# A change to a kernel

A Trainium2 kernel in Tile. Each change is traced through the code before it is run; then its result is given, and at the end why.

## The inputs

From the reference program:

~~~python
D_MODEL = 1024
BATCH = 1
SEQ = 1024
DEPTH = 2
CHUNK = 64
Q_BLOCK = 128
MLA_HEADS = 8
MLA_NOPE = 64
MLA_ROPE = 32
MLA_V = 64
Q_LORA = 384
KV_LORA = 256
ROPE_THETA = 10000.0
SB_HEADS = 8
SB_DIM = 64
C_HEADS = 16
C_DIM = 64
LEFT_CHUNKS = 8
BAND = (LEFT_CHUNKS + 1) * CHUNK
REL_CLIP = 256
D_FF = -(-8 * D_MODEL // (3 * 256)) * 256
EVEN_IN = Q_LORA + KV_LORA + MLA_ROPE + 3 * SB_HEADS * SB_DIM
MIX_EVEN = MLA_HEADS * MLA_V + SB_HEADS * SB_DIM
MIX_ODD = C_HEADS * C_DIM
N_EVEN = (DEPTH + 1) // 2
N_ODD = DEPTH // 2
RMS_EPS = 1e-6
kernel_name = "hybrid_mla_stickbreak_chunkband_encoder"
_drawn_inputs = setup_inputs
def setup_inputs(seed: int = 0) -> dict:
    key = jax.random.key(seed)
    ks = jax.random.split(key, 17)
    f32 = jnp.float32
    def nrm(k, shape, fan_in):
        return jax.random.normal(k, shape, f32) * (fan_in ** -0.5)
    def gain(k, shape):
        return 1.0 + 0.05 * jax.random.normal(k, shape, f32)
    return {
        "x": jax.random.normal(ks[0], (BATCH, SEQ, D_MODEL), f32),
        "ev_w_in": nrm(ks[1], (N_EVEN, D_MODEL, EVEN_IN), D_MODEL),
        "ev_g_cq": gain(ks[2], (N_EVEN, Q_LORA)),
        "ev_w_uq": nrm(ks[3], (N_EVEN, Q_LORA, MLA_HEADS * (MLA_NOPE + MLA_ROPE)), Q_LORA),
        "ev_g_ckv": gain(ks[4], (N_EVEN, KV_LORA)),
        "ev_w_ukv": nrm(ks[5], (N_EVEN, KV_LORA, MLA_HEADS * (MLA_NOPE + MLA_V)), KV_LORA),
        "ev_w_out": nrm(ks[6], (N_EVEN, MIX_EVEN, D_MODEL), MIX_EVEN),
        "od_w_qkv": nrm(ks[7], (N_ODD, D_MODEL, 3 * MIX_ODD), D_MODEL),
        "od_rel_bias": 0.1 * jax.random.normal(ks[8], (N_ODD, C_HEADS, 2 * REL_CLIP + 1), f32),
        "od_w_out": nrm(ks[9], (N_ODD, MIX_ODD, D_MODEL), MIX_ODD),
        "g_mix": gain(ks[10], (DEPTH, D_MODEL)),
        "g_ffn": gain(ks[11], (DEPTH, D_MODEL)),
        "w_gate": nrm(ks[12], (DEPTH, D_MODEL, D_FF), D_MODEL),
        "w_up": nrm(ks[13], (DEPTH, D_MODEL, D_FF), D_MODEL),
        "w_down": nrm(ks[14], (DEPTH, D_FF, D_MODEL), D_FF),
        "g_final": gain(ks[15], (D_MODEL,)),
    }
def setup_inputs(seed=0):
    import zlib
    import numpy as np
    out = dict(_drawn_inputs(seed))
    spreads = {}
    factors = {'ev_g_cq': 8.0, 'ev_g_ckv': 8.0, 'od_rel_bias': 31.517, 'g_ffn': 5.368}
    for name, (base, spread) in spreads.items():
        noise = np.random.default_rng([zlib.crc32(name.encode()), seed]).standard_normal(out[name].shape)
        drawn = base * np.exp(spread * noise) if base else spread * noise
        out[name] = __import__('jax').numpy.asarray(drawn.astype(out[name].dtype))
    for name, factor in factors.items():
        out[name] = (out[name] * factor).astype(out[name].dtype)
    return out
~~~

## The kernel

This version passes the check below. Parts that the changes do not touch are left out, as marked.

~~~python
# ... lines 1 to 3 stand in the diff
import concourse.tile as tile
from concourse import mybir
from concourse._compat import with_exitstack
F32 = mybir.dt.float32
F32R = mybir.dt.float32r
AF = mybir.ActivationFunctionType
ALU = mybir.AluOpType
AX = mybir.AxisListType
P = 128
S = 1024
D = 1024
KD = D // P
HALF = 512
FT = 22
GROUPS = [3, 3, 3, 2]
NEG = -(2.0 ** 100)
ZMAX = 88.0
MM_US = 0.216
HEAP = 60
LOADS = 4
AHEAD = 2
LAG = 2
# ... lines 26 to 32 stand in the diff
        self.u = [([], []), ([], [])]
        self.acc = [None, None]
        self.r = [None, None]
        self.rc = [None, None]
        self.ops = {x: [] for x in ("11", "21", "22", "t1", "t2", "t3", "t4")}
class Weight:
    def __init__(self, parts, per=HALF):
        self.parts, self.per = parts, per
    def at(self, c, n):
# ... lines 42 to 101 stand in the diff
        self.n = 0
        pool = lambda name, bufs, **k: ctx.enter_context(tc.tile_pool(name=name, bufs=bufs, **k))
        self.cp = pool("consts", 1)
        self.wp = pool("weights", 1)
        self.hp = pool("heap", HEAP)
        self.lp = pool("loads", LOADS)
        self.sp = pool("small", 4)
        self.ps = pool("psum", 1, space=bass.MemoryType.PSUM)
        self.dp = pool("spill", 1, space=bass.MemoryType.DRAM)
        self.pending = []
    def nm(self, s):
        self.n += 1
        return f"{s}{self.n}"
    @contextmanager
    def phase(self, name, temps):
        with self.tc.tile_pool(name=name, bufs=1) as self.tp:
            self.temps = temps
            yield
    def unit(self, dt=F32, shape=(P, HALF)):
        return self.hp.tile(list(shape), dt, tag="u", name=self.nm("u"))
    def load(self, src):
        t = self.lp.tile([P, HALF], F32, tag="ld", name=self.nm("ld"))
        self.nc.sync.dma_start(t, src)
        return t
    def tmp(self, role, dt=F32, shape=None):
        bufs, cols = self.temps[role]
        if shape is None:
            shape = (P, 2, HALF) if cols == 1024 else (P, cols)
        return self.tp.tile(list(shape), dt, tag=role, bufs=bufs, name=self.nm(role))
    def bank(self):
        return self.ps.tile([P, HALF], F32, tag="mm", bufs=2, name=self.nm("mm"))
    def banks(self):
        return self.ps.tile([P, 2, HALF], F32, tag="z", bufs=2, name=self.nm("z"))
    def out_bank(self):
        return self.ps.tile([P, HALF], F32, tag="o", bufs=2, name=self.nm("o"))
    def load_consts(self):
# ... lines 138 to 147 left out
        raw = self.tmp("f")
        nc.gpsimd.affine_select(out=raw[:, 0:P], in_=self.ones, pattern=[[-1, P]], compare_op=ALU.is_ge,
                                fill=0.0, base=0, channel_multiplier=1)
        nc.vector.memset(raw[:, P:2 * P], 1.0)
        nc.vector.memset(raw[:, 2 * P:], 0.0)
        self.masks = cp.tile([P, HALF], F32R, name="masks")
        nc.vector.tensor_copy(self.masks, raw)
        self.tri, self.carry_ones = self.masks[:, 0:P], self.masks[:, P:2 * P]
        self.zeros = self.masks[:, 2 * P:3 * P]
        self.negblk = cp.tile([4, 4], F32, name="negblk")
# ... lines 158 to 163 stand in the diff
        if eng[0] == "a":
            self.nc.scalar.copy(hi, src)
        else:
            self.eng(eng).tensor_copy(hi, src)
    def rest(self, eng, lo, src, hi):
        self.eng(eng).tensor_tensor(lo, src, hi.bitcast(F32), ALU.subtract)
    def split(self, src, hi, lo, eng_hi="act", eng_lo="pool"):
        self.round_to(eng_hi, hi, src)
        self.rest(eng_lo, lo, src, hi)
    def wtile(self, t, part, dt):
        if t:
            return self.tmp("v" + part, dt)
        return self.wp.tile([P, HALF], dt, tag="w" + part, bufs=4, name=self.nm("w" + part))
    def weight(self, src, n=1024, eng_hi="act", eng_lo="pool", into=None):
        parts = []
        for c in range(0, n, HALF):
            w = min(HALF, n - c)
            raw = self.wtile(0, "r", F32)
            hi, lo = into[c // HALF] if into else (self.wtile(0, "h", F32R), self.wtile(0, "l", F32R))
            self.nc.sync.dma_start(raw[:, :w], src[:, c:c + w])
            self.split(raw[:, :w], hi[:, :w], lo[:, :w], eng_hi, eng_lo)
            parts.append((hi, lo))
        return Weight(parts)
    def mm3(self, out, wh, wl, xh, xl, first, last, onto=False):
        mm = self.nc.tensor.matmul
        mm(out, wh, xh, start=first, stop=False, skip_group_check=onto)
        mm(out, wh, xl, start=False, stop=False, skip_group_check=onto)
        mm(out, wl, xh, start=False, stop=last, skip_group_check=onto)
    def dense(self, out, w, x, ks, m=P):
        for i, k in enumerate(ks):
            self.mm3(out, *w.at(k * m, m), x[0][k], x[1][k], i == 0, i == len(ks) - 1)
            yield 3 * MM_US
    def now(self, gen):
        for _ in gen:
            pass
    def square_sum(self, acc, t, eng="dve"):
        n = t.shape[-1]
        if acc is None:
            acc = self.unit()[:, :n]
# ... lines 203 to 210 left out
    def rstd(self, acc, dim, ps=None):
        nc = self.nc
        n = acc.shape[-1]
        ps = (self.out_bank() if ps is None else ps)[:, :n]
        nc.tensor.matmul(ps, self.ones, acc, start=True, stop=True)
        v, l, r = (self.unit()[:, :n] for _ in range(3))
        nc.scalar.activation(l, ps, AF.Ln, bias=self.eps, scale=1.0 / dim)
        nc.vector.tensor_scalar(v, ps, -0.5 / dim, -0.5e-6, ALU.mult, ALU.add)
        nc.scalar.activation(r, l, AF.Exp, scale=-0.5)
        nc.vector.tensor_tensor(v, v, r, ALU.mult)
        nc.vector.tensor_tensor(v, v, r, ALU.mult)
        nc.vector.scalar_tensor_tensor(r, v, 1.5, r, ALU.add, ALU.mult)
        return r
    def feed(self, s, hf, t, gi, eng="dve"):
        g = self.g[:, gi:gi + 1]
        hi, lo = self.unit(F32R), self.unit(F32R)
        self.nc.scalar.activation(hi, t, AF.Identity, scale=g)
# ... lines 228 to 230 left out
        s.acc[hf] = self.square_sum(s.acc[hf], t, eng)
    def close(self, s, hf, dim=D, columns=False):
        ps = self.out_bank()
# ... lines 234 to 245 left out
    def start(self, vts, proj):
# ... lines 247 to 252 left out
        def token_values(hf, k):
# ... lines 254 to 262 left out
            wh, wl = vw[k // 4].at(k % 4 * 256, 256)
            for r in range(4):
                ts = slice(r * P, (r + 1) * P)
                self.mm3(psv[hf][:, r // 2, r % 2 * 256:r % 2 * 256 + 256], s.u[hf][0][k][:, ts],
                         s.u[hf][1][k][:, ts], wh, wl, k == 0 and r % 2 == 0, k == KD - 1 and r % 2 == 1)
        def query_key(hf, k):
            if k == 0:
                psq[hf] = [self.bank(), self.bank()]
            for i in range(2):
                self.mm3(psq[hf][i], *qk[i].at(k * P, P), s.u[hf][0][k], s.u[hf][1][k], k == 0, k == KD - 1)
        def root(hf):
            pss[hf] = self.out_bank()
            s.r[hf] = self.rstd(s.acc[hf], D, pss[hf])
        def put(hf):
            for i in range(2):
                self.sb_put(i, psq[hf][i], s.r[hf], proj)
            self.columns(s, hf, pss[hf])
            for b in range(2):
                self.put_values(s, psv[hf][:, b, :], 4 * hf + 2 * b, 256, vts)
        events = [(8 * hf + k, token_values, hf, k) for hf in range(2) for k in range(KD)]
        events += [(8 * hf + k + (2.1, 4.1)[hf], query_key, hf, k) for hf in range(2) for k in range(KD)]
        events += [(7.9, root, 0), (10.2, put, 0), (15.2, root, 1), (99, put, 1)]
        for _, f, *args in sorted(events, key=lambda e: e[0]):
            f(*args)
        return s
    def spill(self, name):
        return [[self.dp.tile([P, HALF], F32, name=f"{name}{h}_{k}") for k in range(KD)] for h in range(2)]
    def out_loads(self, o_row, last, parts):
        for k in range(KD):
            if k != last:
                t, hi, lo = self.load(o_row[k]), self.unit(F32R), self.unit(F32R)
# ... lines 294 to 460 stand in the diff
            for m in range(KD):
                while hold and len(held) < min(m + 3, KD):
# ... lines 463 to 468 stand in the diff
            st.pop(0)()
            if st:
                keep.append(st)
        stages[0]()
        if len(stages) > 1:
            keep.append(list(stages[1:]))
        self.pending = keep
    def flush(self):
        while self.pending:
            keep = []
            for st in self.pending:
                st.pop(0)()
                if st:
                    keep.append(st)
            self.pending = keep
    def weave(self, attn, total, fill, cost):
        done = spent = 0.0
        for w in attn:
            done += w
            while spent < cost * done / total:
                got = next(fill, None)
                if got is None:
                    break
                spent += got
        for _ in fill:
            pass
    def values(self, wsrc, s, kper, nk, ng, vts, hfs):
# ... lines 496 to 500 left out
        for b0 in range(4 * hfs[0], 4 * hfs[-1] + 4, per):
            ps = self.bank()
            for b in range(per):
                hf, r = divmod(b0 + b, 4)
                ts = slice(r * P, (r + 1) * P)
                for k in range(nk):
                    wh, wl = ws[k // kper].at(k % kper * ncol, ncol)
# ... lines 508 to 530 left out
    def sb_put(self, i, ps, r, out):
# ... lines 532 to 537 left out
        up, down = slice(0, 64), slice(64, 128)
# ... lines 539 to 554 left out
        for hf in range(2):
# ... lines 556 to 559 left out
    def sb_step(self, p, hf, j, proj, vt, st, o_d):
# ... lines 561 to 564 left out
        ks = slice(r * P, (r + 1) * P)
        diag = kh == hf
        top = j == 4 * hf + 3
        c0 = r * P if diag else 0
        cs = slice(c0, HALF)
# ... lines 570 to 634 left out
        for hf in range(2):
# ... lines 636 to 642 left out
        self.cs, self.kc = [], []
        w = self.weight(a["w_c"][5], eng_lo="dve")
        for hf in range(2):
# ... lines 646 to 667 left out
        for hf in hfs:
# ... lines 669 to 682 left out
        for hf in hfs:
# ... lines 684 to 691 left out
    def mla_project(self, p, cq, ckv, out, role="c", hfs=(0, 1)):
# ... lines 693 to 708 left out
        qs, ks = proj
# ... lines 710 to 766 left out
        qs, ks = proj
# ... lines 768 to 814 left out
    def band_max(self, hf, proj, tq):
        nc = self.nc
        qs, ks = proj
        m2 = self.sp.tile([P, 2, 4, 2], F32, tag="m2", name=self.nm("m2"))
        for r in range(4):
            i = 4 * hf + r
            for kh in range(hf + 1):
                b0 = max(i - 4, 4 * kh)
                b1 = min(i, 4 * kh + 3)
                n = (b1 - b0 + 1) * P
                k0 = (b0 - 4 * kh) * P
# ... lines 826 to 837 left out
    def band_attend(self, p, hf, proj, tk, vt, o_d):
        nc = self.nc
        mm = nc.tensor.matmul
        qs, ks = proj
        st = {}
        order = [0, 1, 2, 3] if hf == 0 else [3, 4, 5, 6, 7, 2, 1, 0]
        for n, j in enumerate(order):
            kh, r = divmod(j, 4)
            bs = slice(r * P, (r + 1) * P)
            i0, i1 = max(j, 4 * hf), min(j + 4, 4 * hf + 3)
            cs = slice((i0 - 4 * hf) * P, (i1 - 4 * hf + 1) * P)
            xs = slice((i0 - j) * P, (i1 - j + 1) * P)
            def scores(ex, kh=kh, bs=bs, cs=cs, xs=xs):
# ... lines 851 to 854 left out
                nc.vector.tensor_tensor(ex[:, :, cs], z[:, :, cs], tk[:, :, xs], ALU.add)
                nc.scalar.activation(ex[:, :, cs], ex[:, :, cs], AF.Exp)
            self.soft_step(LAG, scores, cs, st, vt, j, n == 0, n == len(order) - 1, (o_d[hf], p, p == 7))
            yield 1.0 - 0.25 * (3 - i1 + i0)
    def with_max(self, steps, maxes, skip, every=1):
        for n, w in enumerate(steps):
            if n >= skip and (n - skip) % every == 0:
                next(maxes, None)
            yield w
        for _ in maxes:
            pass
    def chain(self, *gens):
        for g in gens:
            yield from g
    def free(self, gen):
        for _ in gen:
            yield 0.0
    def ending(self, gen):
        yield from gen
        self.flush()
    def mixer0(self, h_d):
        nc, a = self.nc, self.a
# ... lines 877 to 883 stand in the diff
            proj = ([[], []], [[], []], [])
            u = self.start(vts[0:2], proj)
            vgen = lambda w, g, hf: self.values(w, u, 4, KD, 1, vts[2 * g:2 * g + 2], hf)
            raw = [[[], []], [[], []]]
            cq, ckv = Stream(), Stream()
            va = [[] for _ in range(4)]
            mla = ([[], []], [[], []])
            def prepare():
                yield from self.mla_latent([0, 1, 2], u, raw)
                yield from self.with_max(self.mla_latent([3, 4], u, raw), self.mla_norm(0, raw, cq), 0, 4)
                for hf in range(2):
                    nc.vector.tensor_tensor(self.cs[hf], self.cs[hf], cq.r[hf], ALU.mult)
                queries = self.chain(*[self.mla_query(e, cq, mla[0][e], "f", (0, 1)) for e in range(2)])
                yield from self.with_max(queries, self.mla_norm(1, raw, ckv), 2, 2)
                yield from self.values([a["w_uv"][0]], ckv, 2, 2, 2, va, [0, 1])
                yield from self.mla_keys(0, ckv, mla[1], "f", (0, 1))
                yield from self.free(self.mla_max(0, mla))
            for p in range(4):
                nxt = ([[], []], [[], []], [])
# ... lines 903 to 911 left out
                proj = nxt
            for p in range(4):
                nxt = ([[], []], [[], []])
                first, second = (self.mla_attend(p, hf, mla, va[p], o_d) for hf in range(2))
                top = lambda hf: self.mla_max(hf, mla)
                if p < 3:
                    att = self.chain(self.with_max(first, top(1), 0), self.with_max(second, self.mla_max(0, nxt), 4))
                    fill, cost = self.mla_project(p + 1, cq, ckv, nxt), 13.0
                    if p == 2:
                        fill, cost = self.mla_project(3, cq, ckv, nxt, "c", [0]), 8.0
                    self.weave(att, 7.0, fill, cost)
                else:
                    o_p = [[None] * KD, [None] * KD]
                    first = self.with_max(first, self.out_loads(o_d[0], 3, o_p[0]), 0)
                    second = self.with_max(second, self.out_loads(o_d[1], 3, o_p[1]), 0)
                    fill = self.chain(self.mla_project(3, cq, ckv, mla, "c", [1]), self.free(top(1)))
                    self.weave(self.ending(first), 2.5, fill, 4.0)
                    o_p[0][3] = o_d[0][3]
# ... lines 930 to 943 stand in the diff
                                             vts[2 * g:2 * g + 2], hf)
            self.now(vgen(0, [0, 1]))
            new = lambda: ([[], []], [[], []])
            proj = new()
            self.now(self.band_project(0, u, proj))
            tq, tk = self.band_bias(0, "bias_q"), self.band_bias(0, "bias_k")
            self.now(self.band_max(0, proj, tq))
            for p in range(8):
                nxt, fill, cost, tqn, tkn = new(), iter(()), 0.0, None, None
                if p < 6:
                    fill = self.chain(self.band_project(p + 1, u, nxt), vgen(p // 2 + 1, [p % 2]))
                    cost = 28.0
                elif p == 6:
                    fill, cost = self.band_project(7, u, nxt, [0]), 16.0
                def late(p=p, nxt=nxt):
                    nonlocal tqn, tkn
                    tqn, tkn = self.band_bias(p + 1, "bias_q"), self.band_bias(p + 1, "bias_k")
                    yield from self.band_max(0, nxt, tqn)
                first, second = (self.band_attend(p, hf, proj, tk, vts[p], o_d) for hf in range(2))
                top = self.band_max(1, proj, tq)
                if p < 7:
                    self.weave(self.chain(self.with_max(first, top, 1), self.with_max(second, late(), 4)), 6.8,
                               fill, cost)
                else:
                    o_p = [[None] * KD, [None] * KD]
                    first = self.with_max(first, self.out_loads(o_d[0], 7, o_p[0]), 0)
                    second = self.with_max(second, self.out_loads(o_d[1], 7, o_p[1]), 0)
                    fill = self.chain(self.band_project(7, u, proj, [1]), self.free(top))
                    self.weave(self.ending(first), 2.5, fill, 8.0)
                    o_p[0][7] = o_d[0][7]
# ... lines 974 to 986 stand in the diff
            self.feed(nxt, hf, h, G_MIX1 + m)
            nc.sync.dma_start(h1_d[hf][m], h)
# ... lines 989 to 996 stand in the diff
            hf, cs = parts[n]
            r = self.rstd(acc[n], D)
            per = HALF // (cs.stop - cs.start)
            for k0 in range(0, KD, per):
                y = self.unit()
                for k in range(k0, k0 + per):
                    h = s.h[hf][k][:, cs]
                    eng = nc.vector if n == 2 and k % 3 != 1 else nc.gpsimd
                    eng.tensor_tensor(y[:, (k - k0) * (HALF // per):][:, :HALF // per], h, r, ALU.mult)
                nc.sync.dma_start(a["y"][hf, k0:k0 + per, :, cs].rearrange("k p c -> p k c"),
                                  y.rearrange("p (k c) -> p k c", k=per))
        def to_out(n, m):
            hf, cs = parts[n]
            h = s.h[hf][m][:, cs]
            acc[n] = self.square_sum(acc[n], h)
            nc.scalar.activation(h, h, AF.Identity, scale=self.g[:, G_FIN + m:G_FIN + m + 1])
            if n and m == 0:
                finish(n - 1)
# ... lines 1015 to 1021 stand in the diff
def _ktiles(w, cols):
    w = w[:, cols]
    kt = w.shape[0] // P
    return np.ascontiguousarray(w.reshape(kt, P, w.shape[1]).transpose(1, 0, 2)).reshape(P, -1)
def _mtiles(w, m=P):
    return np.stack([_ktiles(w, np.arange(i, i + m)) for i in range(0, w.shape[1], m)])
def _layout(i):
    out = {}
    xT = np.ascontiguousarray(i["x"][0].T)
    out["x"] = np.ascontiguousarray(xT.reshape(KD, P, 2, HALF).transpose(2, 0, 1, 3))
# ... lines 1032 to 1037 left out
    c.append(np.concatenate([rope, swap, rope, swap]))
# ... lines 1039 to 1057 left out
    out["w_out0"] = _mtiles(i["ev_w_out"][0])
# ... lines 1059 to 1065 left out
    out["w_out1"] = _mtiles(i["od_w_out"][0])
    out["w_gate"] = np.stack([_mtiles(i["w_gate"][l]) for l in range(2)])
    out["w_up"] = np.stack([_mtiles(i["w_up"][l]) for l in range(2)])
    w = np.stack([_mtiles(i["w_down"][l]) for l in range(2)])
    order, i0 = [], 0
# ... lines 1071 to 1110 left out
~~~

## The check

Each version is built for the chip and then run in the instruction-level simulator with its race detector on. The run must end, and the outputs must be finite and agree with the reference within bounds. A version can fail by a data race, a semaphore race, a deadlock, NaN or inf, wrong values, a read of memory that it has not written, or a refusal by the build. The simulator fills memory that was never written with NaN and refuses most reads of bytes that still belong to an earlier tile. Tile gives a tile its slot at its first write; tiles of one tag take their slots in the order in which the code first writes them, while other ready work may be reordered; a deadlock over slots is found when the kernel is built.

## Change 1, to the kernel above

~~~diff
--- before.py
+++ after.py
@@ -1,3 +1,4 @@
+from collections import defaultdict
 from contextlib import ExitStack, contextmanager
 import numpy as np
 import concourse.bass as bass
@@ -26,7 +27,8 @@
 G_MIX0, G_FFN0, G_MIX1, G_FFN1, G_FIN, G_CQ, G_CKV, G_N = 0, 8, 16, 24, 32, 40, 43, 45
 MIX0_TEMPS = {"a": (4, 1024), "b": (3, 1024), "c": (4, 1024), "f": (3, 512)}
 BAND_TEMPS = {"a": (3, 1024), "b": (2, 1024), "f": (2, 512), "bias": (3, 1280), "t": (2, 512), "y": (4, 512)}
-FFN_TEMPS = {"vr": (4, 512), "vh": (4, 512), "vl": (4, 512), "s": (4, 512), "e": (9, 512)}
+FFN_TEMPS = {"vr": (4, 512), "vh": (3, 512), "vl": (3, 512), "s": (4, 512), "e": (8, 512), "x": (3, 512)}
+HI, LO = 4, 3
 class Stream:
     def __init__(self):
         self.h = [[], []]
@@ -42,60 +44,70 @@
         hi, lo = self.parts[c // self.per]
         cs = slice(c % self.per, c % self.per + n)
         return hi[:, cs], lo[:, cs]
+class Pinned:
+    def __init__(self, tc, eng):
+        self.tc, self.eng = tc, eng
+    def __getattr__(self, name):
+        f = getattr(self.eng, name)
+        return lambda *a, **k: self.tc.keep_in_program_order(f(*a, **k))
+class PinnedCore:
+    def __init__(self, tc):
+        nc = tc.nc
+        self.sync = nc.sync
+        self.tensor, self.vector, self.scalar, self.gpsimd = (
+            Pinned(tc, e) for e in (nc.tensor, nc.vector, nc.scalar, nc.gpsimd))
 class Pair:
     def __init__(self, trunk, t, n, srcs):
         self.k, self.t, self.n = trunk, t, n
-        self.srcs, self.raw = srcs, {}
-    def load(self, *names):
-        for x in names:
-            self.raw[x] = self.k.wtile(self.t, "r", F32)
-            self.k.nc.sync.dma_start(self.raw[x][:, :self.n], self.srcs[x])
-    def sums(self):
-        self.load("21", "22")
-        tt, n, r = self.k.nc.vector.tensor_tensor, self.n, self.raw
-        cut = lambda x: x[:, :n]
-        r["s1"], r["s2"] = self.k.tmp("s"), self.k.tmp("s")
-        tt(cut(r["s1"]), cut(r["21"]), cut(r["22"]), ALU.add)
-        tt(cut(r["s2"]), cut(r["s1"]), cut(r["11"]), ALU.subtract)
-        tt(cut(r["21"]), cut(r["11"]), cut(r["21"]), ALU.subtract)
-        tt(cut(r["12"]), cut(r["12"]), cut(r["s2"]), ALU.subtract)
-        r["s3"], r["s4"] = r["21"], r["12"]
-    def operand(self, name):
-        if name in ("11", "12"):
-            self.load(name)
-        k, n = self.k, self.n
-        hi, lo = k.wtile(self.t, "h", F32R), k.wtile(self.t, "l", F32R)
-        k.split(self.raw[name][:, :n], hi[:, :n], lo[:, :n])
-        if name == "12":
-            self.sums()
-        return Weight([(hi, lo)])
+        self.srcs, self.raw, self.parts = srcs, {}, {}
+    def load(self, x, role=None):
+        self.raw[x] = self.k.tmp(role) if role else self.k.wtile(self.t, "r", F32)
+        self.k.nc.sync.dma_start(self.raw[x][:, :self.n], self.srcs[x])
+    def sum(self, x):
+        r = self.raw
+        if x in ("s1", "s2"):
+            r[x] = self.k.tmp("s")
+        else:
+            r[x] = r[{"s3": "21", "s4": "12"}[x]]
+        a, b, op = {"s1": ("21", "22", ALU.add), "s2": ("s1", "11", ALU.subtract), "s3": ("11", "21", ALU.subtract),
+                    "s4": ("12", "s2", ALU.subtract)}[x]
+        n = self.n
+        self.k.nc.vector.tensor_tensor(r[x][:, :n], r[a][:, :n], r[b][:, :n], op)
+    def hi(self, x):
+        t = self.k.wtile(self.t, "h", F32R)
+        self.parts[x] = [t, None]
+        self.k.nc.scalar.copy(t[:, :self.n], self.raw[x][:, :self.n])
+    def lo(self, x):
+        t = self.k.wtile(self.t, "l", F32R)
+        self.parts[x][1] = t
+        n = self.n
+        self.k.rest("dve", t[:, :n], self.raw[x][:, :n], self.parts[x][0][:, :n])
 class Seven:
-    USES = {"1": ("11", "11"), "2": ("12", "21"), "6": ("s2", "t2"), "5": ("s1", "t1"), "7": ("s3", "t3"),
-            "4": ("22", "t4"), "3": ("s4", "22")}
-    def __init__(self, trunk, make, moving, put):
-        self.k, self.make, self.moving, self.put = trunk, make, moving, put
-        self.pairs = None
-        self.y, self.z = [None, None], [None, None]
-    def step(self, p, t):
+    ORDER = "1256374"
+    USES = {"1": ("11", "11"), "2": ("12", "21"), "5": ("s1", "t1"), "6": ("s2", "t2"), "3": ("s4", "22"),
+            "7": ("s3", "t3"), "4": ("22", "t4")}
+    def __init__(self, trunk, pairs, moving, put):
+        self.k, self.pairs, self.moving, self.put = trunk, pairs, moving, put
+        self.when = {}
+        self.x, self.y, self.z = None, [None, None], [None, None]
+    def hi(self, p, t):
+        self.pairs[t].hi(self.USES[p][0])
+    def lo(self, p, t):
+        self.pairs[t].lo(self.USES[p][0])
+    def product(self, p, t):
         k = self.k
-        if self.pairs is None:
-            self.pairs = [self.make(i) for i in range(2)]
+        if self.x is None:
             self.x = k.banks()
-        a, b = self.USES[p]
-        w, xs = self.pairs[t].operand(a), self.moving(b)
         if p == "2":
             self.y[t] = k.out_bank()
         if p == "5":
             self.z[t] = k.bank()
-        ps = self.y[t] if p == "2" else self.z[t] if p in "53" else self.x[:, t, :]
+        a, b = self.USES[p]
+        w, xs = Weight([tuple(self.pairs[t].parts[a])]), self.moving[b]
+        self.ps = self.y[t] if p == "2" else self.z[t] if p in "53" else self.x[:, t, :]
         for i, (xh, xl) in enumerate(xs):
             wh, wl = w.at(i * P, P)
-            k.mm3(ps, wh, wl, xh, xl, p in "125" and i == 0, i == len(xs) - 1, p in "6743")
-        self.put(p, t, ps)
-    def run(self, products):
-        for p in products:
-            for t in range(2):
-                self.step(p, t)
+            k.mm3(self.ps, wh, wl, xh, xl, p in "125" and i == 0, i == len(xs) - 1, p in "6743")
 class Trunk:
     def __init__(self, ctx, tc, a):
         self.tc, self.nc, self.a = tc, tc.nc, a
@@ -158,6 +170,11 @@
         nc.vector.memset(self.negblk, -1.0)
         nc.gpsimd.affine_select(out=self.negblk, in_=self.negblk, pattern=[[1, 4]],
                                 compare_op=ALU.is_equal, fill=0.0, base=0, channel_multiplier=-1)
+    @contextmanager
+    def pinned(self):
+        nc, self.nc = self.nc, PinnedCore(self.tc)
+        yield
+        self.nc = nc
     def eng(self, e):
         return self.nc.gpsimd if e[0] == "p" else self.nc.vector
     def round_to(self, eng, hi, src):
@@ -294,167 +311,242 @@
                 self.split(t, hi, lo, "act", "pool" if k % 2 else "dve")
                 parts[k] = hi, lo
                 yield
-    def out_half(self, hf, w, parts, resid, goff, ks, s, h_d):
-        nc = self.nc
+    def out_half(self, hf, w, parts, resid, ks, s, h_d, early=0):
         o = [x[0] for x in parts], [x[1] for x in parts]
-        ahead = []
+        ahead, wts = [], []
         for m in range(KD):
             while len(ahead) < min(AHEAD, KD - m):
                 ahead.append(self.load(resid(hf, m + len(ahead))))
             x, h = ahead.pop(0), self.unit()
-            wt = self.weight(w[m])
+            while len(wts) < min(early + 1, KD - m):
+                wts.append(self.weight(w[m + len(wts)], eng_lo="dve" if early else "pool"))
             ps = self.bank()
-            yield from self.dense(ps, wt, o, ks)
-            nc.vector.tensor_tensor(h, ps, x, ALU.add)
-            nc.sync.dma_start(h_d[hf][m], h)
+            yield from self.dense(ps, wts.pop(0), o, ks)
+            self.nc.vector.tensor_tensor(h, ps, x, ALU.add)
+            self.nc.sync.dma_start(h_d[hf][m], h)
             s.h[hf].append(h)
             s.acc[hf] = self.square_sum(s.acc[hf], h)
-        if hf == 0:
-            self.blocks(s, hf, goff)
     def parted(self, t, eng="dve"):
         hi, lo = self.unit(F32R), self.unit(F32R)
         self.split(t, hi, lo, "act", eng)
         return hi, lo
-    def blocks(self, s, hf, goff):
-        nc, ops, u = self.nc, s.ops, s.h
-        tt = nc.vector.tensor_tensor
-        r = self.rstd(s.acc[hf], D)
-        n = KD // 2
+    def normal(self, s, hf, j, goff, r):
+        self.nc.vector.scalar_tensor_tensor(s.h[hf][j], s.h[hf][j], self.g[:, goff + j:goff + j + 1], r, ALU.mult, ALU.mult)
+    def blocks0(self, s, goff):
+        r = self.rstd(s.acc[0], D)
+        yield
+        for x, k0 in (("11", 0), ("21", KD // 2)):
+            for j in range(k0, k0 + KD // 2):
+                self.normal(s, 0, j, goff, r)
+                s.ops[x].append(self.parted(s.h[0][j]))
+                yield
+    def blocks1(self, s, goff):
+        tt, u, n, t2 = self.nc.vector.tensor_tensor, s.h, KD // 2, []
+        s.r[1] = self.rstd(s.acc[1], D)
+        yield
         for k in range(n):
-            for j in (k, k + n):
-                nc.vector.scalar_tensor_tensor(u[hf][j], u[hf][j], self.g[:, goff + j:goff + j + 1], r, ALU.mult, ALU.mult)
-            if hf:
-                a0, b0, a1, b1 = u[0][k], u[0][k + n], u[1][k], u[1][k + n]
-                tt(a0, a1, a0, ALU.subtract)
-                ops["22"].append(self.parted(b1, "pool"))
-                tt(a1, b1, a1, ALU.subtract)
-                tt(b1, b1, a0, ALU.subtract)
-                ops["t2"].append(self.parted(b1))
-                ops["t1"].append(self.parted(a0))
-                ops["t3"].append(self.parted(a1, "pool"))
-                tt(b0, b0, b1, ALU.subtract)
-                ops["t4"].append(self.parted(b0))
-            else:
-                ops["11"].append(self.parted(u[0][k]))
-                ops["21"].append(self.parted(u[0][k + n], "pool"))
-    def ffn(self, layer, s, goff, h_d, parts, hold, done):
+            self.normal(s, 1, k, goff, s.r[1])
+            tt(u[0][k], u[1][k], u[0][k], ALU.subtract)
+            s.ops["t1"].append(self.parted(u[0][k]))
+            yield
+        for k in range(n):
+            self.normal(s, 1, n + k, goff, s.r[1])
+            t2.append(self.unit())
+            tt(t2[k], u[1][n + k], u[0][k], ALU.subtract)
+            s.ops["t2"].append(self.parted(t2[k]))
+            yield
+        for k in range(n):
+            s.ops["22"].append(self.parted(u[1][n + k]))
+            yield
+        for k in range(n):
+            tt(u[1][k], u[1][n + k], u[1][k], ALU.subtract)
+            s.ops["t3"].append(self.parted(u[1][k]))
+            yield
+        for k in range(n):
+            tt(u[0][n + k], u[0][n + k], t2[k], ALU.subtract)
+            s.ops["t4"].append(self.parted(u[0][n + k]))
+            yield
+    def hidden(self, layer, i, s, spill, at, after):
         nc, a = self.nc, self.a
         tt = nc.vector.tensor_tensor
+        gate, h, kept = {}, {}, {}
+        def pair(t):
+            w = a[("w_gate", "w_up")[t]][layer]
+            return Pair(self, t, HALF, {x + y: w[2 * i + (x == "2"), :, (y == "2") * HALF:][:, :HALF]
+                                        for x in "12" for y in "12"})
+        def put(p, t, ps):
+            if p in "156":
+                c = kept[p, t] = self.lp.tile([P, HALF], F32, tag="ld", name=self.nm("ld")) if p == "1" else self.tmp("e")
+                nc.scalar.copy(c, ps)
+                return
+            name = {"2": "11", "3": "12", "7": "22", "4": "21"}[p]
+            if p == "4":
+                if t == 0:
+                    gate[name] = self.tmp("e")
+                    nc.scalar.activation(gate[name], ps, AF.Silu)
+                else:
+                    tt(gate[name], ps, gate[name], ALU.mult)
+                    h[name] = gate[name]
+                return
+            c = kept[{"2": "1", "3": "6", "7": "5"}[p], t]
+            tt(c, ps, c, ALU.add)
+            if t == 0:
+                nc.scalar.activation(c, c, AF.Silu)
+                gate[name] = c
+            else:
+                tt(c, c, gate[name], ALU.mult)
+                h[name] = c
+        sv = Seven(self, [pair(0), pair(1)], s.ops, put)
+        def sub(out, x, y):
+            def go():
+                h[out] = h[{"t1": "11", "t2": "22", "t3": "12", "t4": "21"}[out]]
+                tt(h[out], h[x], h[y], ALU.subtract)
+            return go
+        def hi(x):
+            def go():
+                kept[x] = self.tmp("x", F32R)
+                nc.scalar.copy(kept[x], h[x])
+                nc.sync.dma_start(spill[i][x][0], kept[x].bitcast(F32))
+            return go
+        def lo(x):
+            def go():
+                t = h[x].bitcast(F32R)
+                self.rest("dve", t, h[x], kept[x])
+                nc.sync.dma_start(spill[i][x][1], h[x])
+            return go
+        def raw(x):
+            return lambda: nc.sync.dma_start(spill[i][x][0], h[x])
+        def schedule():
+            q = sv.when["4", 1]
+            if len(spill[i]) == 4:
+                for x, n in (("11", sv.when["2", 1] + 1), ("12", sv.when["3", 1] + 1), ("22", q), ("21", q + 1)):
+                    at[n].append(hi(x))
+                    at[n + 1].append(lo(x))
+                return
+            for x, p in (("11", "2"), ("22", "7"), ("21", "4")):
+                after[sv.when[p, 1]].append(raw(x))
+            for n, x, y, z in ((-1, "t1", "12", "11"), (-1, "t3", "22", "12"), (1, "t2", "22", "t1"), (2, "t4", "21", "t2")):
+                at[q + n].append(sub(x, y, z))
+            for n, x in enumerate(("t1", "t2", "t3", "t4")):
+                at[q + 3 + n].append(hi(x))
+                at[q + 5 + n].append(lo(x))
+        sv.schedule = schedule
+        return sv
+    def down(self, layer, i0, c, rnd, ops, total):
+        nc, a = self.nc, self.a
+        c0, n = 2 * i0 * P, c * P
+        def pair(t):
+            m = 2 * (2 * rnd + t)
+            return Pair(self, t, n, {x + y: a["w_down"][layer, m + (x == "2"), :, c0 + (y == "2") * n:][:, :n]
+                                     for x in "12" for y in "12"})
+        def put(p, t, ps):
+            m = 2 * (2 * rnd + t)
+            h = total(*{"1": (0, m), "2": (0, m), "5": (1, m + 1), "7": (1, m + 1), "6": (1, m), "3": (1, m),
+                        "4": (0, m + 1)}[p])
+            nc.vector.tensor_tensor(h, ps, h, ALU.add)
+        sv = Seven(self, [pair(0), pair(1)], ops, put)
+        sv.schedule = lambda: None
+        return sv
+    def ffn(self, layer, s, rest, goff, h_d, parts, hold, done):
         npair = FT // 2
         plain = npair - GROUPS[-1]
-        names = lambda i: ("11", "21", "12", "22") if i >= plain else ("11", "21", "t2", "t1", "t3", "t4", "22")
-        spill = [{x: self.dp.tile([P, HALF], F32, name=f"f{layer}_{i}_{x}") for x in names(i)} for i in range(npair)]
-        def hidden(i):
-            gate = {}
-            h = {}
-            def make(t):
-                w = a[("w_gate", "w_up")[t]][layer]
-                return Pair(self, t, HALF, {x + y: w[2 * i + (x == "2"), :, (y == "2") * HALF:][:, :HALF]
-                                            for x in "12" for y in "12"})
-            def found(t, name, src, out):
-                if t == 0:
-                    nc.scalar.activation(out, src, AF.Silu)
-                    gate[name] = out
-                else:
-                    eng = nc.vector if name == "21" else nc.gpsimd
-                    eng.tensor_tensor(out, src, gate[name], ALU.mult)
-                    h[name] = out
-            kept = {}
-            def put(p, t, ps):
-                if p in "165":
-                    c = kept[p, t] = self.lp.tile([P, HALF], F32, tag="ld", name=self.nm("ld")) if p == "1" else self.tmp("e")
-                    nc.scalar.copy(c, ps)
-                if p in "23":
-                    c = kept["1" if p == "2" else "6", t]
-                    tt(c, ps, c, ALU.add)
-                    found(t, "11" if p == "2" else "12", c, c)
-                if p == "7":
-                    c = kept["5", t]
-                    tt(c, ps, c, ALU.add)
-                    found(t, "22", c, c)
-                if p == "4":
-                    found(t, "21", ps, self.tmp("e") if t == 0 else gate["21"])
-                if p == "3" and t == 1:
-                    if i < plain:
-                        for x, (y, op, v) in {"t1": ("12", ALU.subtract, "11"), "t2": ("22", ALU.subtract, "t1"),
-                                              "t3": ("22", ALU.subtract, "12"), "t4": ("21", ALU.subtract, "t2")}.items():
-                            h[x] = self.tmp("e")
-                            tt(h[x], h[y], h[v], op)
-                    for x in names(i):
-                        nc.sync.dma_start(spill[i][x], h[x])
-            return Seven(self, make, lambda b: s.ops[b], put)
+        raws = ("11", "21", "22")
+        spill = []
+        for i in range(npair):
+            names = ("11", "21", "12", "22") if i >= plain else raws + ("t1", "t2", "t3", "t4")
+            spill.append({x: [self.dp.tile([P, HALF], F32, name=f"f{layer}_{i}_{x}{e}")
+                              for e in range(1 if i < plain and x in raws else 2)] for x in names})
         hs = [[None] * KD, [None] * KD]
+        at, after = defaultdict(list), defaultdict(list)
         def total(hf, m):
             if hs[hf][m] is None:
                 hs[hf][m] = self.unit()
-                nc.sync.dma_start(hs[hf][m], h_d[hf][m])
+                self.nc.sync.dma_start(hs[hf][m], h_d[hf][m])
             return hs[hf][m]
-        def part(i, x, eng="dve"):
-            return self.parted(self.load(spill[i][x]), eng)
-        def cols(i0, c):
-            return 2 * i0 * P, c * P
-        def down(i0, c, rnd, ops):
-            c0, n = cols(i0, c)
-            def make(t):
-                m = 2 * (2 * rnd + t)
-                return Pair(self, t, n, {x + y: a["w_down"][layer, m + (x == "2"), :, c0 + (y == "2") * n:][:, :n]
-                                         for x in "12" for y in "12"})
-            def moving(b):
-                if b not in ops:
-                    ops[b] = [part(i, b) for i in range(i0, i0 + c)]
-                return ops[b]
-            kept = {}
-            def put(p, t, ps):
-                m = 2 * (2 * rnd + t)
-                add = lambda h, x, eng=nc.vector: eng.tensor_tensor(h, x, h, ALU.add)
-                if p in "16":
-                    kept[p, t] = self.tmp("e")
-                    nc.scalar.copy(kept[p, t], ps)
-                if p == "2":
-                    add(total(0, m), ps)
-                    add(total(0, m), kept["1", t], nc.gpsimd)
-                if p == "5":
-                    add(total(1, m + 1), ps)
-                if p == "7":
-                    add(total(1, m + 1), ps)
-                if p == "4":
-                    add(total(0, m + 1), ps)
-                if p == "3":
-                    add(total(1, m), ps)
-                    add(total(1, m), kept["6", t], nc.gpsimd)
-            return Seven(self, make, moving, put)
-        todo = [hidden(i) for i in range(npair)]
-        i0 = 0
-        for c in GROUPS[:-1]:
-            ops = {}
-            todo += [down(i0, c, rnd, ops) for rnd in range(2)]
-            i0 += c
-        todo[0].step("1", 0)
-        self.blocks(s, 1, goff)
+        def operand(i, x):
+            ts = []
+            for e in range(2):
+                ts.append(self.unit(F32R))
+                self.nc.sync.dma_start(ts[e].bitcast(F32), spill[i][x][e])
+            return tuple(ts)
+        for _ in range(KD):
+            next(rest)
+        with self.pinned():
+            todo = [self.hidden(layer, i, s, spill, at, after) for i in range(npair)]
+            prev, i0 = todo[-1], 0
+            groups = []
+            for c in GROUPS[:-1]:
+                ops = {x: [] for x in s.ops}
+                groups.append((prev, i0, c, ops))
+                todo += [self.down(layer, i0, c, rnd, ops, total) for rnd in range(2)]
+                prev, i0 = todo[-1], i0 + c
+            steps = [(sv, p, t) for sv in todo for p in Seven.ORDER for t in range(2)]
+            steps[4:18] = steps[14:18] + steps[4:14]
+            for n, (sv, p, t) in enumerate(steps):
+                sv.when[p, t] = n
+            self.arrange(todo, at, after)
+            for sv in todo:
+                sv.schedule()
+            for prev, j0, c, ops in groups:
+                for p in Seven.ORDER:
+                    x, n = Seven.USES[p][1], prev.when[p, 1]
+                    for k in range(c):
+                        i = j0 + k
+                        if x in raws:
+                            self.staged(at, after, n + 1 + k, spill[i][x][0], ops[x])
+                        else:
+                            after[n + 1].append(lambda i=i, x=x, ops=ops: ops[x].append(operand(i, x)))
+            first = groups[0][0].when
+            need = [x for m in (0, 4) for x in ((0, m), (0, m + 2), (1, m + 1), (1, m + 3), (1, m), (1, m + 2),
+                                                (0, m + 1), (0, m + 3))]
+            for n, who in enumerate(need):
+                k = first["1", 0] - 4 if n < 4 else first[Seven.ORDER[n // 2 - 2], 1] + 2
+                after[k].append(lambda who=who: total(*who))
+            c = GROUPS[-1]
+            last = {}
+            for x, p in (("11", "1"), ("21", "2"), ("12", "5"), ("22", "6")):
+                after[prev.when[p, 1] + 2].append(
+                    lambda x=x: last.update({x: [operand(i, x) for i in range(i0, i0 + c)]}))
+            todo1 = self.blocks1(s, goff)
+            after[0].append(lambda: next(todo1))
+            for n, k in ((3, 1), (4, 1), (5, 1), (6, 1), (7, 2), (8, 2), (9, 2), (10, 2), (11, 2), (12, 2), (13, 2), (14, 2)):
+                at[n] += [lambda: next(todo1)] * k
+            def run(n):
+                if n >= 0:
+                    sv, p, t = steps[n]
+                    sv.product(p, t)
+                for f in at.pop(n, ()):
+                    f()
+                for f, d in ((Seven.hi, HI), (Seven.lo, LO)):
+                    if 0 <= n + d < len(steps):
+                        w, q, e = steps[n + d]
+                        f(w, q, e)
+                if n >= 0:
+                    sv.put(p, t, sv.ps)
+                for f in after.pop(n, ()):
+                    f()
+            lead = min(min(at), min(after), -HI)
+            k0 = KD * KD - KD + 2 * lead
+            b0 = self.blocks0(s, goff)
+            for k, _ in enumerate(rest):
+                if k % 4 == 2:
+                    next(b0, None)
+                if k >= k0 and lead < 0 and k % 2:
+                    run(lead)
+                    lead += 1
+            for n in range(lead, len(steps)):
+                run(n)
+            assert not after and not at, (dict(at), dict(after))
         s.h = hs
-        todo[0].step("1", 1)
-        todo[0].run("2")
-        todo[1].run("1")
-        for n, sv in enumerate(todo):
-            sv.run("657")
-            if n < len(todo) - 1:
-                todo[n + 1].run("12" if n else "2")
-            sv.run("43")
-        c = GROUPS[-1]
-        c0, n = cols(i0, c)
-        h1 = [[[], []], [[], []]]
-        for hf in range(2):
-            for x in range(2):
-                for i in range(i0, i0 + c):
-                    hi, lo = part(i, f"{x + 1}{hf + 1}")
-                    h1[hf][0].append(hi)
-                    h1[hf][1].append(lo)
+        nc, a = self.nc, self.a
+        c0 = 2 * i0 * P
+        h1 = [[[p[e] for x in "12" for p in last[f"{x}{hf + 1}"]] for e in range(2)] for hf in range(2)]
         wsrc = lambda m: a["w_down"][layer, m, :, c0:c0 + 2 * c * P]
         def add(w, hf, m, cs=slice(0, HALF)):
             ps = self.bank()[:, 0:cs.stop - cs.start]
             x = [t[:, cs] for t in h1[hf][0]], [t[:, cs] for t in h1[hf][1]]
             self.now(self.dense(ps, w, x, range(2 * c)))
-            tt(hs[hf][m][:, cs], ps, hs[hf][m][:, cs], ALU.add)
+            nc.vector.tensor_tensor(hs[hf][m][:, cs], ps, hs[hf][m][:, cs], ALU.add)
         self.use_exp_ln()
         held = []
         for n, (hf, cs) in enumerate(parts):
@@ -463,6 +555,38 @@
                     held.append(self.weight(wsrc(len(held)), 2 * c * P, into=[(self.unit(F32R), self.unit(F32R))]))
                 add(held[m] if hold else self.weight(wsrc(m), 2 * c * P), hf, m, cs)
                 done(n, m)
+    def staged(self, at, after, n, src, ops):
+        got = {}
+        def load():
+            got["raw"] = self.load(src)
+        def hi():
+            got["hi"] = self.unit(F32R)
+            self.nc.scalar.copy(got["hi"], got["raw"])
+        def lo():
+            t = self.unit(F32R)
+            self.rest("dve", t, got["raw"], got["hi"])
+            ops.append((got["hi"], t))
+        after[n].append(load)
+        at[n + 3].append(hi)
+        at[n + 4].append(lo)
+    def arrange(self, todo, at, after):
+        for t in range(2):
+            for n, sv in enumerate(todo):
+                w, pair = sv.when, sv.pairs[t]
+                sums = [("s1", "5"), ("s2", "6"), ("s4", "3"), ("s3", "7")]
+                for k, (x, p) in enumerate(sums):
+                    at[(w[p, t] - HI - 1) if n else k // 2 * 2 + t - 2].append(lambda x=x, pair=pair: pair.sum(x))
+                if n == 0:
+                    for x in ("11", "12", "21", "22"):
+                        after[-8 + t].append(lambda x=x, pair=pair: pair.load(x))
+                if n + 1 < len(todo):
+                    nx = todo[n + 1].pairs[t]
+                    if n == 0:
+                        for k, x in ((-6, "11"), (-4, "12"), (6, "22")):
+                            after[k + t].append(lambda x=x, nx=nx: nx.load(x, "e"))
+                    for k, x in ((w["7", t] - HI - 1, "11"), (w["3", t] - LO, "12"), (w["7", t] - LO, "21"),
+                                 (w["4", t] - LO, "22")):
+                        after[k].append(lambda x=x, nx=nx: nx.load(x))
     def step(self, *stages):
         keep = []
         for st in self.pending:
@@ -877,7 +1001,7 @@
         o_d = self.spill("o0_")
         out = Stream()
         ks = [4, 5, 6, 7, 0, 1, 2, 3]
-        half = lambda hf: self.out_half(hf, a["w_out0"], o_p[hf], lambda hf, m: a["x"][hf, m], G_FFN0, ks, out, h_d)
+        half = lambda hf, *e: self.out_half(hf, a["w_out0"], o_p[hf], lambda hf, m: a["x"][hf, m], ks, out, h_d, *e)
         with self.phase("mix0", MIX0_TEMPS):
             self.load_consts()
             vts = [[] for _ in range(4)]
@@ -930,14 +1054,13 @@
                     self.weave(self.ending(second), 6.5, half(0), 41.5)
                     o_p[1][3] = o_d[1][3]
                 mla = nxt
-            self.now(half(1))
-        return out
+        return out, half(1, 1)
     def mixer1(self, u, h_d, h2_d):
         a = self.a
         o_d = self.spill("o1_")
         out = Stream()
-        half = lambda hf: self.out_half(hf, a["w_out1"], o_p[hf], lambda hf, m: h_d[hf][m], G_FFN1,
-                                        list(range(KD)), out, h2_d)
+        half = lambda hf, *e: self.out_half(hf, a["w_out1"], o_p[hf], lambda hf, m: h_d[hf][m], list(range(KD)), out,
+                                            h2_d, *e)
         with self.phase("band", BAND_TEMPS):
             vts = [[] for _ in range(8)]
             vgen = lambda g, hf: self.values([a["w_v1"][2 * g], a["w_v1"][2 * g + 1]], u, 4, KD, 1,
@@ -974,13 +1097,12 @@
                     self.weave(self.ending(second), 5.0, half(0), 41.5)
                     o_p[1][7] = o_d[1][7]
                 proj, tq, tk = nxt, tqn, tkn
-            self.now(half(1))
-        return out
+        return out, half(1, 1)
     def run(self):
         nc, a = self.nc, self.a
         self.use_exp_ln()
         h_d, h1_d, h2_d = (self.spill(f"h{i}_") for i in range(3))
-        s = self.mixer0(h_d)
+        s, rest = self.mixer0(h_d)
         nxt = Stream()
         def to_mixer1(hf, m):
             h = s.h[hf][m]
@@ -989,8 +1111,8 @@
             if m == KD - 1:
                 self.close(nxt, hf, columns=True)
         with self.phase("ffn0", FFN_TEMPS):
-            self.ffn(0, s, G_FFN0, h_d, [(hf, slice(0, HALF)) for hf in range(2)], False, to_mixer1)
-        s = self.mixer1(nxt, h1_d, h2_d)
+            self.ffn(0, s, rest, G_FFN0, h_d, [(hf, slice(0, HALF)) for hf in range(2)], False, to_mixer1)
+        s, rest = self.mixer1(nxt, h1_d, h2_d)
         parts = [(0, slice(0, HALF)), (1, slice(0, HALF // 2)), (1, slice(HALF // 2, HALF))]
         acc = [None] * len(parts)
         def finish(n):
@@ -1015,7 +1137,7 @@
             if n == len(parts) - 1 and m == KD - 1:
                 finish(n)
         with self.phase("ffn1", FFN_TEMPS):
-            self.ffn(1, s, G_FFN1, h2_d, parts, True, to_out)
+            self.ffn(1, s, rest, G_FFN1, h2_d, parts, True, to_out)
 @with_exitstack
 def tile_trunk(ctx: ExitStack, tc: tile.TileContext, a):
     Trunk(ctx, tc, a).run()
~~~

### Trace

1. Hunks in order.
   - Import of `defaultdict`.
   - `FFN_TEMPS`: vh and vl go 4→3, e 9→8, new x with 3; `HI, LO = 4, 3`.
   - `Pinned`, `PinnedCore`: order wrappers for four engines; sync stays plain.
   - `Pair`, `Seven`: load, sum, hi, lo and product become separate calls; the order becomes "1256374".
   - `out_half` with `early`; `blocks` becomes `blocks0` and `blocks1`.
   - `hidden`, `down`, `ffn`: an `at`/`after` table drives everything; spills of the t operands become hi/lo pairs.
   - `staged`, `arrange`: timed loads (tags ld, wr, vr, e) and sums (tag s).
   - `mixer0`, `mixer1`, `run`: the second `out_half` is returned and run inside the ffn phase.

2. Temps space. Before: 4+4+4+4+9 = 25 tiles of 512 columns. After: 4+3+3+4+8+3 = 25. There is no growth.

3. Lead-in. `rest` has 64 yields; 8 are taken first, so k runs 0..55. `lead` = -8 from `after[-8 + t]`, so `k0` = 64-8-16 = 40. The odd k of 41..55 give eight calls, `run(-8)` to `run(-1)`. `blocks0` has 9 yields and k%4==2 is met 14 times, finishing at k=34. Weights 6 and 7 of `out_half` are already split when `run(-8)` comes (m=6 starts at k=40). The first "wh" of the new phase comes at run(-4), k=49, inside m=7, after the matmuls of m=6. Four slots suffice.

4. Step table. `steps[4:18] = ...` gives sv0: 1 at 0,1; 2 at 2,3; 5 at 8,9; 6 at 10,11; 3 at 12,13; 7 at 14,15; 4 at 16,17. sv1 has 1 and 2 at 4..7 and its rest at 18..27. Later objects start at 28, 42 and so on; hidden 10 starts at 140.

5. Does the new order still give the right sums? x holds 1, 1+6, 1+6+7, 1+6+7+4; z holds 5, 5+3; y holds 2. Outputs: 11 = kept1+y, 12 = kept6+z, 22 = kept5+x after 7, 21 = x after 4. These are the combinations of the old version. `down` adds the same terms straight into `total`. Right.

6. Are operands there in time? `blocks1` has 1+20 yields; `after[0]` takes one, at[3..6] four, at[7..14] sixteen. t1 is ready at 6 (used at 8), t2 at 8 (10), 22 at 10 (12), t3 at 12 (14), t4 at 14 (16). Each in-place difference follows its last reader.

7. Raw weights. sv0: s1 and s2 at t-2, s4 and s3 at t; lo of 12 is at -1+t, before s4 overwrites it. sv1 reads 11 and 12 early from "e" and is reloaded at 9+t. s1 of sv1 at 13+t reads 22 loaded at 6+t and 21 loaded at 11+t. The vr slots of sv0 free at t, 9+t, 11+t and 13+t; the loads come at 9+t (two), 11+t and 13+t in `after`, which runs later than `lo`. For t=1 the vh tiles live three at most, even if the one being multiplied is counted.

8. Could "e" run out? Six early tiles: four end by step 4, two by 14. sv0's 5 and 6 copies come at 8..11 and gate 21 at 16. At 21 the live ones are three of sv0 (until 23, 24, 25) and four of sv1: seven of eight. In the steady state fewer.

9. Could "x" run out? Hidden 8 has q=125, hi at 128..131 and lo at 130..133; hidden 9 adds hi of 11 at 130. At 130, lo of t1 is listed first, then t3 and 11: live t2, t3, 11. At 131, lo of t2 precedes hi of t4. Three suffice.

10. Does "ld" deadlock? After 144 the live tiles are h11 of hidden 10 plus loads at 142, 143, 144, 144: five against four. The fifth load is on unpinned sync. h11 is released by the lo and its DMA at 145, which do not depend on that load; its hi comes only at 147. The load is merely late. The next takes the slot freed at 146, before its hi at 148. Closed by `self.sync = nc.sync`.

11. Heap, 60 units. During `out_half`: 16 for o, 16 h, 16 ops, 2 acc, about 4 temporaries. In `blocks1` the start of t3 has 12 h, 4 t2 and 40 ops = 56, peak 58. All ops are 56 units. At 136 four totals bring exactly 60. From 143 each two totals and six operand units follow the release of eight: 11 after 141, 21 after 143, t1 after 145. It never exceeds 60. The totals end as 16 with 42 operands, 58.

12. PSUM: mm 2, z 2x2, o 2 banks, eight in all. sv1's y at 6,7 follows the readers of 2,3; sv1's z at 18 follows 13; sv2's x at 28 follows 17. Accumulation without a fresh start stays in the same bank, and no other group opens there. This agrees with the Trainium skill's PSUM page, where a first matmul clears the whole bank's bits.

13. Spill integrity. `raw("11")` is sent after the product 2 and t1 overwrites at q-1; Tile orders the overwrite behind the DMA. t1 = 12-11, t3 = 22-12, t2 = 22-t1, t4 = 21-t2, with t1 listed before t3 at q-1. The hi/lo DMAs use F32 views on both sides, so nothing casts; the Trainium skill's DMA page requires a GpSimd issue for a cast. The loaded bytes were rounded to F32R by their writers. Whether the builder asks for a rounding producer directly is not shown.

14. Moving `half(1)` out of the phase: `o_p` is bound when the generator is made, and `out_loads` fills heap units. The last entry, `o_d[1][3]` or `o_d[1][7]`, is made in left-out lines, so its pool cannot be shown. The tiles that `out_half` itself makes come from lp, hp, wp and PSUM only.

15. Weighing. No printed line leads to a failure. The riskiest new accesses are the fifth "ld" load at 144, closed by the release at 145 ahead of its reader, and the heap at exactly 60, closed by the release of eight units before each eight new ones. What remains is the F32R tile filled by DMA and the left-out origin of the last `o_d` entry. The forecast is a pass.

Verdict before the run: it passes the check (chance of passing: 77 in 100).

### Result

The version deadlocked.

~~~text
DeadlockException: Deadlock detected!
Tile u2340_10888 (needed by I-10889, InstDMACopy from kernel.py::470) is waiting for a slot of tag 'u' of pool 'heap' (bufs=60); all of that tag's slots are held by u1951_9365, u1952_9367, u1953_9369, u1954_9371, u1983_9526, u1984_9528, u2000_9587, u2001_9589, u2023_9658, u2024_9660, u2042_9724, u2043_9726, u2053_9777, u2054_9779, u2070_9837, u2071_9839, u2204_10378, u2205_10380, u2206_10382, u2207_10384, u2208_10386, u2209_10388, u2220_10429, u2221_10431, u2222_10433, u2223_10435, u2224_10437, u2225_10439, u2286_10729, u2287_10731, u2288_10733, u2289_10735, u2296_10768, u2302_10781, u2303_107 [cut]
Tile wr2345_10908 (needed by I-10909, InstDMACopy from kernel.py::65) is waiting for a slot of tag 'wr' of pool 'weights' (bufs=4); all of that tag's slots are held by wr2259_10597, wr2299_10775, wr2300_10777, wr2324_10846.
Tile vr2353_10934 (needed by I-10935, InstDMACopy from kernel.py::65) is waiting for a slot of tag 'vr' of pool 'ffn0' (bufs=4); all of that tag's slots are held by vr2262_10613, vr2310_10808, vr2311_10810, vr2334_10876.
Tile ld2360_10968 (needed by I-10969, InstDMACopy from kernel.py::136) is waiting for a slot of tag 'ld' of pool 'loads' (bufs=4); all of that tag's slots are held by ld2301_10779, ld2312_10812, ld2354_10936, ld2357_10952.
If the tiles on a line above must be live at the same time, raise bufs= for their tag or give some of them another tag.
  line 1228, in kernel: with tile.TileContext(nc) as tc:
~~~

## Trying a fix

`u2340` is the sixth unit of `operand` for t2 of the third down group, at step 204. The cut list shows 16 totals, 12 t3/t4 units of the group in use, then `u2286` to `u2289`: four units in a row, although that group loads six. Only `last` loads four, and it belongs after 227. The loop `for prev, j0, c, ops in groups:` overwrites `prev`, leaving it at the object of steps 196 to 209. So `last` loads at 199, 201, 203 and 205. Up to `u2339` the units are 28, 12 of `last`, 6 t1, 5 t2 and 9 staged: 60. The pinned `staged` work of step 205 needs units behind `u2340`; the other waits likely follow from it. `prev` must keep naming the final down object; renaming the loop variable supplies that. No other printed loop has this slip.

~~~diff
--- before.py
+++ after.py
@@ -488,7 +488,7 @@
             for sv in todo:
                 sv.schedule()
-            for prev, j0, c, ops in groups:
+            for user, j0, c, ops in groups:
                 for p in Seven.ORDER:
-                    x, n = Seven.USES[p][1], prev.when[p, 1]
+                    x, n = Seven.USES[p][1], user.when[p, 1]
                     for k in range(c):
                         i = j0 + k
~~~

`prev` is now the down object of steps 224 to 237, so `last` loads at 227, 229, 231 and 233, each four units after six were released. With 16 totals and 42 operands the heap peaks at 58 there, and the loads at 199 to 205 are gone. No tile is added. The tail, the second layer with `hold`, and the F32R tiles filled by DMA remain the risk. A pass is likelier. Chance of passing: 82 in 100.

The patched version passed the check.

The run confirms that freeing `prev` from the loop cures the fault, and that the tail, the second layer and the F32R tiles filled by DMA pass the check; the patched version was not run on a chip. It does not confirm the first try's likely reading of the other three waits. "Only `last` loads four" is false: four totals are also loaded together, at step 136. The patch adds no order and gives up nothing of the change.

## Why change 1 failed

The deciding rule, that a tile needs a free slot among `bufs=60`, comes from the message and the check. At the step the lines really give, no order that `keep_in_program_order` and the order in which the tiles of tag `u` take their slots allow could satisfy it: third-group operands begin to be released only in `todo[16]`, and the `last` operands are read only by `add`, after all steps. Before the change, the kernel called `part` for the last group only after every `sv.run`, so its tiles never all had to stand beside those of a full group.

On a chip. The build stops while the instructions are being ordered, so no program exists and nothing reaches a chip.

The trace in hindsight. No step visited `after[prev.when[p, 1] + 2].append(`. Step 11 went wrong at "It never exceeds 60. The totals end as 16 with 42 operands, 58." That is the steady load of one full group and leaves out the units of `last`, which the trace never mentions. Evaluating `prev` after the loop gives `todo[14]`. The third group's 7 names × 3 × 2 = 42 units, the 4 × 2 × 2 = 16 of `last` and the 16 totals then make 74 against `HEAP = 60`.

Step 15 called the heap "closed by the release of eight units before each eight new ones". That covers only the change from the FFN operands to the first group, around steps 141 to 155. Its sentence "No printed line leads to a failure." is false too. Step 10 studied `ld` at step 144; the `ld` line in the message names a much later tile, likely stalled behind the heap, so it does not show step 10 to be false. The doubts in steps 13 and 14 about the F32R DMA and the `o_d` origin did not stop the patched version.

To carry over. When a change schedules loads through a table keyed by a variable, evaluate that variable at the line that uses it, including after any loop that reuses its name. Then add the lifetimes of all tiles of the tag at the resulting step.
